# Interleaving the first query products with the paired modulation loop, with related moves of PSUM use, context transposes and value stores

A Trainium2 kernel in Tile, reviewed for correctness before it was run.

## The reference

~~~python
import math
import jax, jax.numpy as jnp
from jax import lax
import numpy as np
D_MODEL = 1024
BATCH = 1
SEQ = 1024
DEPTH = 2
GRID_W = 64
CTX_LEN = 256
EPS = 1e-6
ROPE_THETA = 10000.0
Q_BLOCK = 128
FOURIER_WIDTH = D_MODEL // 4
FOURIER_GROUPS = 4
FOURIER_GROUP_DIM = FOURIER_WIDTH // FOURIER_GROUPS
DIFF_WIDTH = D_MODEL - FOURIER_WIDTH
DIFF_HEAD_DIM = 64
DIFF_V_DIM = 2 * DIFF_HEAD_DIM
DIFF_HEADS = DIFF_WIDTH // DIFF_V_DIM
IN_WIDTH_EVEN = 3 * DIFF_WIDTH + FOURIER_WIDTH
ATTN_SCALE = DIFF_HEAD_DIM ** -0.5
LAMBDA_STD = 0.1
CONV_WIDTH = 31
D_FF = -(-8 * D_MODEL // (3 * 256)) * 256
kernel_name = 'hybrid_diff_fourier_conformer_dit'
def rmsnorm(x, g):
    x32 = x.astype(jnp.float32)
    y = x32 * lax.rsqrt(jnp.mean(x32 * x32, axis=-1, keepdims=True) + EPS)
    return (y * g.astype(jnp.float32)).astype(x.dtype)
def layernorm(x, g, b):
    x32 = x.astype(jnp.float32)
    mu = jnp.mean(x32, axis=-1, keepdims=True)
    xc = x32 - mu
    y = xc * lax.rsqrt(jnp.mean(xc * xc, axis=-1, keepdims=True) + EPS)
    return (y * g.astype(jnp.float32) + b.astype(jnp.float32)).astype(x.dtype)
def modulate(h, shift, scale):
    return h * (1 + scale) + shift
def axial_rope_tables(rows_n):
    row = jnp.repeat(jnp.arange(rows_n, dtype=jnp.float32), GRID_W)
    col = jnp.tile(jnp.arange(GRID_W, dtype=jnp.float32), rows_n)
    axis_dim = DIFF_HEAD_DIM // 2
    inv_freq = ROPE_THETA ** (-jnp.arange(0, axis_dim, 2, dtype=jnp.float32) / axis_dim)
    ang = jnp.concatenate([row[:, None] * inv_freq, col[:, None] * inv_freq], axis=-1)
    return jnp.cos(ang), jnp.sin(ang)
def apply_rope(x, cos, sin):
    x1, x2 = jnp.split(x, 2, axis=-1)
    c = cos[:, None, :].astype(x.dtype)
    s = sin[:, None, :].astype(x.dtype)
    return jnp.concatenate([x1 * c - x2 * s, x1 * s + x2 * c], axis=-1)
def rope_heads(q, cos, sin):
    B, S, H, two, d = q.shape
    return apply_rope(q.reshape(B, S, H * two, d), cos, sin).reshape(q.shape)
def diff_attend(q, k, v, lam):
    s = jnp.einsum('bqhcd,bkhcd->bhcqk', q, k, preferred_element_type=jnp.float32) * ATTN_SCALE
    p = jax.nn.softmax(s, axis=-1)
    a = p[:, :, 0] - lam * p[:, :, 1]
    return jnp.einsum('bhqk,bkhe->bqhe', a.astype(v.dtype), v)
def fourier_groups(f, w):
    B, T, _ = f.shape
    fg = f.reshape(B, T, FOURIER_GROUPS, FOURIER_GROUP_DIM).astype(jnp.float32)
    z = jnp.fft.fft2(fg, axes=(1, 3), norm='ortho').real.astype(f.dtype)
    return jnp.einsum('btgc,gce->btge', z, w).reshape(B, T, FOURIER_WIDTH)
def split_proj(u):
    B, T, _ = u.shape
    q, k, v, f = jnp.split(u, [DIFF_WIDTH, 2 * DIFF_WIDTH, 3 * DIFF_WIDTH], axis=-1)
    return (q.reshape(B, T, DIFF_HEADS, 2, DIFF_HEAD_DIM),
            k.reshape(B, T, DIFF_HEADS, 2, DIFF_HEAD_DIM),
            v.reshape(B, T, DIFF_HEADS, DIFF_V_DIM),
            f)
def merge_heads(o, f, subln_g, fourier_w, w_out, lambda_init):
    B, T = o.shape[:2]
    o = (rmsnorm(o, subln_g) * (1.0 - lambda_init)).reshape(B, T, DIFF_WIDTH)
    return jnp.concatenate([o, fourier_groups(f, fourier_w)], axis=-1) @ w_out
def diff_fourier_mixer(h_l, h_c, cos, sin, w_in, lq1, lk1, lq2, lk2, subln_g, fourier_w, w_out,
                       lambda_init, ctx_update):
    B, S, _ = h_l.shape
    q_l, k_l, v_l, f_l = split_proj(h_l @ w_in)
    q_c, k_c, v_c, f_c = split_proj(h_c @ w_in)
    q_l = rope_heads(q_l, cos, sin)
    k_l = rope_heads(k_l, cos, sin)
    lam = (jnp.exp(jnp.sum(lq1.astype(jnp.float32) * lk1.astype(jnp.float32)))
           - jnp.exp(jnp.sum(lq2.astype(jnp.float32) * lk2.astype(jnp.float32))) + lambda_init)
    k_all = jnp.concatenate([k_c, k_l], axis=1)
    v_all = jnp.concatenate([v_c, v_l], axis=1)
    n_blk = S // Q_BLOCK
    q_blocks = jnp.moveaxis(q_l.reshape(B, n_blk, Q_BLOCK, DIFF_HEADS, 2, DIFF_HEAD_DIM), 1, 0)
    o = lax.map(lambda qb: diff_attend(qb, k_all, v_all, lam), q_blocks)
    o_l = jnp.moveaxis(o, 0, 1).reshape(B, S, DIFF_HEADS, DIFF_V_DIM)
    y_l = merge_heads(o_l, f_l, subln_g, fourier_w, w_out, lambda_init)
    y_c = None
    if ctx_update:
        y_c = merge_heads(diff_attend(q_c, k_c, v_c, lam), f_c, subln_g, fourier_w, w_out, lambda_init)
    return y_l, y_c
def depthwise_conv(u, w):
    return lax.conv_general_dilated(
        u, w[:, None, :].astype(u.dtype), window_strides=(1,),
        padding=[(CONV_WIDTH // 2, CONV_WIDTH // 2)],
        dimension_numbers=('NWC', 'WIO', 'NWC'), feature_group_count=u.shape[-1])
def conformer_conv(h, pw1_w, pw1_b, dw_w, dw_b, ln_g, ln_b, pw2_w, pw2_b):
    a, g = jnp.split(h @ pw1_w + pw1_b, 2, axis=-1)
    u = a * jax.nn.sigmoid(g)
    u = depthwise_conv(u, dw_w) + dw_b
    u = jax.nn.silu(layernorm(u, ln_g, ln_b))
    return u @ pw2_w + pw2_b
def swiglu(h, w1, w3, w2):
    return (jax.nn.silu(h @ w1) * (h @ w3)) @ w2
def setup_inputs(seed: int = 0) -> dict:
    key = jax.random.key(seed)
    ks = iter(jax.random.split(key, 32))
    n_even = (DEPTH + 1) // 2
    n_odd = DEPTH // 2
    f32 = jnp.float32
    def nrm(shape):
        return jax.random.normal(next(ks), shape, f32)
    def w(shape, fan_in):
        return nrm(shape) * fan_in ** -0.5
    def gain(shape):
        return 1.0 + 0.05 * nrm(shape)
    def bias(shape):
        return 0.02 * nrm(shape)
    D = D_MODEL
    return {
        'x': nrm((BATCH, SEQ, D)),
        'c': nrm((BATCH, D)),
        'ctx': nrm((BATCH, CTX_LEN, D)),
        'c_ctx': nrm((D,)),
        'ada_w': w((DEPTH, D, 6 * D), D),
        'ada_b': bias((DEPTH, 6 * D)),
        'mix_norm_g': gain((DEPTH, D)),
        'ffn_norm_g': gain((DEPTH, D)),
        'ffn_w1': w((DEPTH, D, D_FF), D),
        'ffn_w3': w((DEPTH, D, D_FF), D),
        'ffn_w2': w((DEPTH, D_FF, D), D_FF),
        'ev_w_in': w((n_even, D, IN_WIDTH_EVEN), D),
        'ev_lambda_q1': LAMBDA_STD * nrm((n_even, DIFF_HEAD_DIM)),
        'ev_lambda_k1': LAMBDA_STD * nrm((n_even, DIFF_HEAD_DIM)),
        'ev_lambda_q2': LAMBDA_STD * nrm((n_even, DIFF_HEAD_DIM)),
        'ev_lambda_k2': LAMBDA_STD * nrm((n_even, DIFF_HEAD_DIM)),
        'ev_subln_g': gain((n_even, DIFF_V_DIM)),
        'ev_fourier_w': w((n_even, FOURIER_GROUPS, FOURIER_GROUP_DIM, FOURIER_GROUP_DIM), FOURIER_GROUP_DIM),
        'ev_w_out': w((n_even, D, D), D),
        'od_pw1_w': w((n_odd, D, 2 * D), D),
        'od_pw1_b': bias((n_odd, 2 * D)),
        'od_dw_w': w((n_odd, CONV_WIDTH, D), CONV_WIDTH),
        'od_dw_b': bias((n_odd, D)),
        'od_ln_g': gain((n_odd, D)),
        'od_ln_b': bias((n_odd, D)),
        'od_pw2_w': w((n_odd, D, D), D),
        'od_pw2_b': bias((n_odd, D)),
        'final_g': gain((D,)),
    }
def reference(x, c, ctx, c_ctx, ada_w, ada_b, mix_norm_g, ffn_norm_g, ffn_w1, ffn_w3, ffn_w2,
              ev_w_in, ev_lambda_q1, ev_lambda_k1, ev_lambda_q2, ev_lambda_k2, ev_subln_g,
              ev_fourier_w, ev_w_out, od_pw1_w, od_pw1_b, od_dw_w, od_dw_b, od_ln_g, od_ln_b,
              od_pw2_w, od_pw2_b, final_g):
    S = x.shape[1]
    ROWS = S // GRID_W
    cos, sin = axial_rope_tables(ROWS)
    silu_c = jax.nn.silu(c)
    silu_cc = jax.nn.silu(c_ctx)
    xc = ctx
    for i in range(DEPTH):
        j = i // 2
        even = i % 2 == 0
        ctx_update = any(k % 2 == 0 for k in range(i + 1, DEPTH))
        read_ctx = even or ctx_update
        mod_l = jnp.split((silu_c @ ada_w[i] + ada_b[i])[:, None, :], 6, axis=-1)
        h_l = modulate(rmsnorm(x, mix_norm_g[i]), mod_l[0], mod_l[1])
        mod_c = None
        h_c = None
        if read_ctx:
            mod_c = jnp.split((silu_cc @ ada_w[i] + ada_b[i])[None, None, :], 6, axis=-1)
            h_c = modulate(rmsnorm(xc, mix_norm_g[i]), mod_c[0], mod_c[1])
        if even:
            lambda_init = 0.8 - 0.6 * math.exp(-0.3 * i)
            y_l, y_c = diff_fourier_mixer(h_l, h_c, cos, sin, ev_w_in[j], ev_lambda_q1[j], ev_lambda_k1[j],
                                          ev_lambda_q2[j], ev_lambda_k2[j], ev_subln_g[j], ev_fourier_w[j],
                                          ev_w_out[j], lambda_init, ctx_update)
        else:
            conv_args = (od_pw1_w[j], od_pw1_b[j], od_dw_w[j], od_dw_b[j], od_ln_g[j], od_ln_b[j],
                         od_pw2_w[j], od_pw2_b[j])
            y_l = conformer_conv(h_l, *conv_args)
            y_c = conformer_conv(h_c, *conv_args) if ctx_update else None
        x = x + mod_l[2] * y_l
        x = x + mod_l[5] * swiglu(modulate(rmsnorm(x, ffn_norm_g[i]), mod_l[3], mod_l[4]),
                                  ffn_w1[i], ffn_w3[i], ffn_w2[i])
        if ctx_update:
            xc = xc + mod_c[2] * y_c
            xc = xc + mod_c[5] * swiglu(modulate(rmsnorm(xc, ffn_norm_g[i]), mod_c[3], mod_c[4]),
                                        ffn_w1[i], ffn_w3[i], ffn_w2[i])
    return rmsnorm(x, final_g)
_drawn_inputs = setup_inputs
def setup_inputs(seed=0):
    import zlib
    import numpy as np
    out = dict(_drawn_inputs(seed))
    spreads = {}
    factors = {'ev_lambda_q1': 3.104,
     'ev_lambda_q2': 8.0,
     'ev_lambda_k2': 2.751,
     'od_pw1_b': 8.0,
     'od_dw_b': 7.302,
     'od_ln_g': 3.695,
     'od_ln_b': 8.0,
     'od_pw2_b': 6.006}
    for name, (base, spread) in spreads.items():
        noise = np.random.default_rng([zlib.crc32(name.encode()), seed]).standard_normal(out[name].shape)
        drawn = base * np.exp(spread * noise) if base else spread * noise
        out[name] = __import__('jax').numpy.asarray(drawn.astype(out[name].dtype))
    for name, factor in factors.items():
        out[name] = (out[name] * factor).astype(out[name].dtype)
    return out
~~~

## The kernel before

This version passed the check below.

Parts that the change does not touch are left out, as marked.

~~~python
import itertools
from contextlib import ExitStack
import numpy as np
import concourse.bass as bass
import concourse.tile as tile
from concourse import mybir
from concourse._compat import with_exitstack
from concourse.masks import make_identity
F32 = mybir.dt.float32
F32R = mybir.dt.float32r
AF = mybir.ActivationFunctionType
ALU = mybir.AluOpType
AX = mybir.AxisListType
PSUM = bass.MemoryType.PSUM
DRAM = bass.MemoryType.DRAM
P = 128
D = 1024
KT = 8
T = 1024
CT = 256
NK = T + CT
HF = 512
DFF = 2816
NFF = DFF // P
HEADS = 6
EPS = 1e-6
LAM0 = 0.2
SCALE = 0.125
TAPS = 31
PAD = 15
NS = 4
NPA, NPB = 11, 10
NDEF = 5
HOLD = 2
CELLS = ((0, 0), (1, 0), (2, 0), (0, 1), (3, 0), (4, 0), (1, 1), (5, 0), (2, 1), (6, 0), (7, 0)) + tuple((j, 1) for j in range(3, 8))
LOWT = (0, 2)
HOLB = 1
RES = 2
SIG = 0.9
NMP = 0
STEPD = ((0, 1, 1, 2, 3, 4, 5), (0, 1, 1, 1, 2, 2, 2))
NFILL = ({0: 2, 1: 2}, {0: 1, 1: 1, 2: 3}, {3: 9}, {0: 2, 1: 2})
LOWF = tuple(range(4, 20))
LNL = (1, 1, 1, 0, 1, 0, 1, 0)
NEG, NEF = 3, 3
POSB = (0, 1, 2)
NUA = 4
NPR = 3
FQ = (0, 2)
KPQ = 3
MLO = ((1, 0, 1, 0, 1, 0, 1, 0), (1, 0, 1, 0, 1, 0, 1, 0))
ADN = (2, 3, 2, 3, 2, 0)
@with_exitstack
def trunk_kernel(ctx: ExitStack, tc: tile.TileContext, I, out):
    nc = tc.nc
    V, S, G, PE = nc.vector, nc.scalar, nc.gpsimd, nc.tensor
    const = ctx.enter_context(tc.tile_pool(name="const", bufs=1))
    dram = ctx.enter_context(tc.tile_pool(name="dram", bufs=1, space=DRAM))
    hp = ctx.enter_context(tc.tile_pool(name="hp", bufs=8))
    wm = ctx.enter_context(tc.tile_pool(name="wm", bufs=3))
# ... lines 61 to 63 left out
    def hpair(h):
        p = [hp.tile([P, HF + (0 if h else 16)], F32R, tag=f"h{x}{h}", name=f"h{x}{h}") for x in "hl"]
# ... lines 66 to 69 left out
    NOSYNC = mybir.DependencyInfo(mybir.DependencyClass.NoSync, mybir.DependencyReason.DATA)
    def chained(i):
        p = lastk.get(i.ins.engine)
        if p is not None:
            tc.add_manual_dep(i.ins, p, NOSYNC, reason="chained")
# ... lines 75 to 83 left out
    def split(src, tag, pool, shape, lo_eng=None):
        return split_to((pool.tile(shape, F32R, tag=tag + "h", name=tag + "h"),
                         pool.tile(shape, F32R, tag=tag + "l", name=tag + "l")), src, lo_eng)
    def mm3(ps, w, x, first, last):
        (wh, wl), (xh, xl) = w, x
        PE.matmul(ps, wh, xh, start=first, stop=False)
        PE.matmul(ps, wl, xh, start=False, stop=False)
        PE.matmul(ps, wh, xl, start=False, stop=last)
    def gemm(outs, ks, k_outer=False):
        ks = list(ks)
        if k_outer:
            for k in ks:
                for ps, w, x, done in outs:
                    mm3(ps, w(k), x(k), k == ks[0], k == ks[-1])
            for ps, w, x, done in outs:
                done(ps)
        else:
            for ps, w, x, done in outs:
                for k in ks:
                    mm3(ps, w(k), x(k), k == ks[0], k == ks[-1])
                done(ps)
    ident = const.tile([P, P], F32, name="ident")
    make_identity(nc, ident)
    ones = const.tile([P, P], F32, name="ones")
    V.memset(ones, 1.0)
    ones_r = const.tile([P, P], F32R, name="ones_r")
    V.tensor_copy(ones_r, ones)
    epsc = const.tile([P, 1], F32, name="epsc")
    V.memset(epsc, EPS)
    vc0 = const.tile([P, P], F32, name="vc0")
    vc1 = const.tile([P, 96], F32, name="vc1")
    dwc = const.tile([P, 2 * 124], F32, name="dwc")
    mod = const.tile([P, 2, 48], F32, name="mod")
    modc = const.tile([P, 16], F32, name="modc")
    ngc = const.tile([P, 32], F32, name="ngc")
    gm = const.tile([P, 4, KT], F32, name="gm")
    gmc = const.tile([P, KT], F32, name="gmc")
    sc = const.tile([P, 16], F32, name="sc")
    neglam = const.tile([P, 1], F32, name="neglam")
    sg = const.tile([P, 1], F32, name="sg")
    mask2 = const.tile([P, 2], F32, name="mask2")
    PW1B, DWB, LNG, LNB, PW2B, FING, CC, CCX, SUBG, LQ, LK = 0, 16, 24, 32, 40, 48, 56, 64, 72, 73, 74
    ada_w = I["ada_w"]
    mcol = lambda l, m, j: mod[:, l, m * 8 + j:m * 8 + j + 1]
    gcol = lambda i: (lambda j: gm[:, i, j:j + 1])
    scol = lambda l, m: (lambda j: mcol(l, m, j))
    def ada_half(l, m, c5, svec, raw, pool, psp, store):
        acc = pool.tile([P, HF], F32, tag="acc", name="acc")
# ... lines 132 to 144 left out
        ps = psp()
        PE.matmul(ps, ones_r, hi, start=True, stop=False)
        PE.matmul(ps, ones_r, lo, start=False, stop=True)
        a3 = acc.rearrange("p (o n) -> p o n", o=4)
        V.tensor_tensor(a3, ps.rearrange("p (o n) -> p o n", o=4),
# ... lines 150 to 153 left out
    def sumsq_pe(tiles, n, pool, ps):
        for i, t in enumerate(tiles):
            sq = pool.tile([P, n], F32, tag="nsq", name="nsq", bufs=NS)
            S.activation(sq, t, AF.Square)
            PE.matmul(ps[:, :n], ones, sq, start=(i == 0), stop=(i == len(tiles) - 1))
    def neg_rstd(acc, n, inv, pool, ps):
        if acc is not None:
            PE.matmul(ps[:, :n], ones, acc, start=True, stop=True)
        y0 = pool.tile([P, n], F32, tag="ny0", name="ny0")
        kp(S.activation(y0, ps[:, :n], AF.Abs_reciprocal_sqrt, bias=epsc, scale=inv))
        y2 = pool.tile([P, n], F32, tag="nsq", name="ny2", bufs=NS)
# ... lines 165 to 169 left out
    def sumsq(tiles, n, pool):
        acc = None
        for t in tiles:
            sq = pool.tile([P, n], F32, tag="nsq", name="nsq", bufs=NS)
            S.activation(sq, t, AF.Square)
            if acc is None:
                acc = pool.tile([P, n], F32, tag="nacc", name="nacc")
                first = sq
            elif first is not None:
                V.tensor_tensor(acc, first, sq, op=ALU.add)
                first = None
            else:
                V.tensor_tensor(acc, acc, sq, op=ALU.add)
        return acc
    def modulated(t, y, g, s, n, pool, pair, lo_eng=None):
        a = pool.tile([P, n], F32, tag="nsq", name="na", bufs=NS)
# ... lines 186 to 193 left out
    def modulate_half(xt, h, y, gc, sc_, pool, m=0):
        return [modulated(xt[j][h], y, gc(j), sc_(j), HF, pool, hpair(h), V if MLO[m][j] else G) for j in range(KT)]
    def norm_half(xt, h, gc, sc_, pool, ps, between=None):
        acc = sumsq([xt[j][h] for j in range(KT)], HF, pool)
# ... lines 198 to 201 left out
    xd = dram.tile([KT, P, T], F32, name="xd")
    qd = dram.tile([3, 2, 2, P, T], F32, name="qd")
    kd = dram.tile([3, 2, 2, P, NK], F32, name="kd")
    vd = dram.tile([HEADS, P, 10, P], F32, name="vd")
    fd = dram.tile([2, P, T], F32, name="fd")
    md = dram.tile([2, P, 256], F32, name="md")
    pd = dram.tile([16, P, KT, P], F32, name="pd")
# ... lines 209 to 211 left out
    def table(n, pool, bufs):
        t = tabs[n] = pool.tile([P, 2, 2, 258], F32R, tag="tb", name="tb", bufs=bufs)
        G.dma_start(out=t.rearrange("p i v n -> p (i v n)"), in_=I["dft"][n // 4, n % 4])
    qp = None
    def load_qk(h):
        g, hl = h // 2, h % 2
        q = [[qp.tile([P, 2, HF], F32R, tag=f"q{v}", name=f"q{v}") for v in range(2)] for _ in range(2)]
        kk = qp.tile([P, 2, NK], F32R, tag="kk", name="kk")
        rows = slice(hl * 64, hl * 64 + 64)
        for half in range(2):
            for v in range(2):
                for a in range(2):
                    for dup in range(2):
                        nc.sync.dma_start(out=q[half][v].bitcast(F32)[dup * 64 + a * 32:dup * 64 + a * 32 + 32],
                                          in_=qd[g, a, v, rows].rearrange("(c r) t -> r c t", c=2)[:, :, sl(half)])
                    if half == 0:
                        nc.sync.dma_start(out=kk.bitcast(F32)[v * 64 + a * 32:v * 64 + a * 32 + 32],
                                          in_=kd[g, a, v, rows].rearrange("(c r) t -> r c t", c=2))
        return q, kk
    with ExitStack() as ph:
        psg = ph.enter_context(tc.tile_pool(name="ps_a", bufs=6, space=PSUM))
        pss = ph.enter_context(tc.tile_pool(name="ps_s", bufs=2, space=PSUM))
        w2p = ph.enter_context(tc.tile_pool(name="wp_a", bufs=3))
        newps = lambda: psg.tile([P, HF], F32, tag="ps", name="ps")
        smps = lambda: pss.tile([P, HF], F32, tag="pq", name="pq")
        cnt = [0]
        def raw4():
            cnt[0] += 1
            pool = wm if cnt[0] % 2 else w2p
            return pool.tile([P, 4, 256], F32, tag="wr", name="wr", bufs=2)
        w_in = I["w_in"]
        def w_pair(c0, perm, pools=(w2p, wm)):
            res = []
            for kk in range(2):
# ... lines 246 to 249 left out
                hi = pool.tile(shp, F32R, tag="wh", name="wh")
                lo = pool.tile(shp, F32R, tag="wl", name="wl")
# ... lines 252 to 262 left out
            return res
        def wk(w, k, c):
            hi, lo = w[k // 4]
            return hi[:, k % 4, c], lo[:, k % 4, c]
        ld = {}
        def pair_load(p):
            res = []
            for m in range(2):
                for kk in range(2):
                    aw = xtp.tile([P, 4, 256], F32, tag="aw", name="aw", bufs=4)
# ... lines 273 to 278 left out
        def pair_pe(p, aw):
            ps = newps()
# ... lines 281 to 284 left out
            row = xtp.tile([2, HF], F32, tag="row", name="row", bufs=1)
            S.copy(row, ps[0:2, :])
            ps = smps()
            for i in range(4):
                PE.transpose(out=ps[:, 2 * i:2 * i + 2], in_=row[:, i * P:(i + 1) * P], identity=ident[0:2, 0:2])
# ... lines 290 to 292 left out
        def tok_rstd(ss, n, pool):
            y = pool.tile([P, 3, n], F32, tag="yc", name="yc", bufs=2)
# ... lines 295 to 299 left out
        H = [[None] * KT, [None] * KT]
        HC = [None] * KT
        with ExitStack() as st:
            xtp = st.enter_context(tc.tile_pool(name="xtp", bufs=8))
            nw = st.enter_context(tc.tile_pool(name="nw0", bufs=1))
            vr = xtp.tile([P, 2, P], F32, tag="row", name="vr", bufs=1)
            nc.sync.dma_start(out=vr[:, 0, :], in_=I["vecs0"])
            nc.sync.dma_start(out=vr[:75, 1, :], in_=I["vecs1"])
            ps = smps()
            PE.transpose(out=ps[:, 0:128], in_=vr[:, 0, :], identity=ident)
            PE.transpose(out=ps[:, 128:128 + 75], in_=vr[:75, 1, :], identity=ident[:75, :75])
# ... lines 311 to 316 left out
            XT = [[None, None] for _ in range(KT)]
            Y = [None, None]
            W = [[None, None], [None, None]]
# ... lines 320 to 326 left out
            def x_half(h, xr):
                ss = nw.tile([P, 3, 4], F32, name=f"ss{h}")
                for q in range(4):
                    for i in range(2):
                        sq = nw.tile([P, HF], F32, tag="nsq", name="sq", bufs=NS)
                        S.activation(sq, xr[q][:, sl(i)], AF.Square, accum_out=ss[:, i, q:q + 1])
                V.tensor_tensor(ss[:, 2], ss[:, 0], ss[:, 1], op=ALU.add)
                for j in range(KT):
                    ps = newps()
                    for q in range(4):
                        PE.transpose(out=ps[:, q * P:(q + 1) * P], in_=xr[q][:, j * P:(j + 1) * P], identity=ident)
                    t = xtp.tile([P, HF], F32, tag=f"xt{h}", name=f"xt{h}")
                    (V.tensor_copy if j % 2 == 0 else S.copy)(t, ps)
                    XT[j][h] = t
                y = tok_rstd(ss[:, 2], 4, nw)
                dy = nw.tile([P, HF], F32, tag="nsq", name="dy", bufs=NS)
                for q in range(4):
                    V.tensor_scalar(dy[:, q * P:(q + 1) * P], ident, y[:, q:q + 1], None, op0=ALU.mult)
                ps = smps()
                PE.matmul(ps, ones, dy, start=True, stop=True)
                Y[h] = nw.tile([P, HF], F32, name=f"y{h}")
                S.copy(Y[h], ps)
# ... lines 349 to 352 left out
            def w_split(g, kk, raw, lo_eng):
                pool = wm if kk else w2p
                hi = pool.tile([P, 4, 2, 4, 32], F32R, tag="wh", name="wh")
                lo = pool.tile([P, 4, 2, 4, 32], F32R, tag="wl", name="wl")
# ... lines 357 to 361 left out
            def modulate_pair(p):
                V.scalar_tensor_tensor(gm[:, 0, 2 * p:2 * p + 2], mod[:, 0, 8 + 2 * p:10 + 2 * p], 1.0, ngc[:, 2 * p:2 * p + 2],
                                       op0=ALU.add, op1=ALU.mult)
                for j in (2 * p, 2 * p + 1):
                    for h in range(2):
                        H[h][j] = modulated(XT[j][h], Y[h], gm[:, 0, j:j + 1], mcol(0, 0, j), HF, nw, hpair(h))
# ... lines 368 to 387 left out
            with tc.issue_after(ld["i"].ins):
                for j in range(KT):
                    for h in range(2):
                        nc.sync.dma_start(out=xd[j, :, sl(h)], in_=XT[j][h])
        hcp = ph.enter_context(tc.tile_pool(name="hcp", bufs=17))
        rps = ph.enter_context(ExitStack())
        nw = rps.enter_context(tc.tile_pool(name="nw1", bufs=1))
        rp = rps.enter_context(tc.tile_pool(name="rp", bufs=3))
        adp = rps.enter_context(tc.tile_pool(name="adp", bufs=1))
        ada4 = lambda: adp.tile([P, 4, 256], F32, tag="aw", name="aw", bufs=2)
        cosT = rp.tile([P, T], F32, name="cosT", bufs=1)
        sinT = rp.tile([P, T], F32, name="sinT", bufs=1)
        nc.sync.dma_start(out=cosT, in_=I["cosT"])
        nc.sync.dma_start(out=sinT, in_=I["sinT"])
        def rope_store(psA, psB, h, dst, g):
            cs, sn = cosT[:, sl(h)], sinT[:, sl(h)]
            t = [rp.tile([P, HF], F32, tag=f"t{i}", name=f"t{i}", bufs=2 - i % 2) for i in range(4)]
# ... lines 405 to 410 left out
            for a, x in ((0, t[0]), (1, t[2])):
                hi, lo = split(x, "r", rp, [P, HF])
                nc.sync.dma_start(out=dst[g, a, 0, :, sl(h)], in_=hi.bitcast(F32))
                nc.sync.dma_start(out=dst[g, a, 1, :, sl(h)], in_=lo.bitcast(F32))
        def qk_outs(w, dst, g, halves=(0, 1)):
            outs = []
            for h in halves:
                pst = {}
                for a in range(2):
                    pst[a] = newps()
                    def done(_, h=h, a=a, pst=pst):
                        if a == 1:
                            rope_store(pst[0], pst[1], h, dst, g)
                    outs.append((pst[a], lambda k, a=a: wk(w, k, slice(a * P, (a + 1) * P)), lambda k, h=h: H[h][k], done))
            return outs
        def ctx_k(w, g):
            for a in range(2):
                ps = newps()
                for k in range(KT):
                    mm3(ps[:, :CT], wk(w, k, slice(a * P, (a + 1) * P)), HC[k], k == 0, k == KT - 1)
                hi, lo = split(ps[:, :CT], "r", rp, [P, CT], lo_eng=V)
                nc.sync.dma_start(out=kd[g, a, 0, :, T:], in_=hi.bitcast(F32))
                nc.sync.dma_start(out=kd[g, a, 1, :, T:], in_=lo.bitcast(F32))
        gemm(qk_outs(W[0], qd, 0) + qk_outs(W[1], qd, 1, (0,)), range(KT), k_outer=True)
        gemm(qk_outs(W[1], qd, 1, (1,)), range(KT))
        wq2 = w_pair(512, True)
        wf = w_pair(2304, False)
        vr = nw.tile([P, 2, P], F32, tag="pre", name="vr2", bufs=2)
        for i in range(2):
            nc.sync.dma_start(out=vr[:124, i, :], in_=I["dww"][i * 124:(i + 1) * 124, :])
        ps = smps()
        for i in range(2):
            PE.transpose(out=ps[:, i * 124:(i + 1) * 124], in_=vr[:124, i, :], identity=ident[:124, :124])
# ... lines 444 to 448 left out
        lp = nw.tile([P, 2], F32, tag="lp", name="lp")
        V.tensor_tensor(lp[:, 0:1], vc1[:, LQ:LQ + 1], vc1[:, LK:LK + 1], op=ALU.mult)
        V.tensor_scalar(mask2, mask2, lp[:, 0:1], None, op0=ALU.mult)
        ps = smps()
        PE.matmul(ps[:, 0:2], ones, mask2, start=True, stop=True)
        S.activation(lp, ps[:, 0:2], AF.Exp)
        V.scalar_tensor_tensor(neglam, lp[:, 1:2], -LAM0, lp[:, 0:1], op0=ALU.add, op1=ALU.subtract)
        for c in range(2):
            tb = nw.tile([P, 2, P], F32, tag="pre", name="tb", bufs=2)
            wf_ = nw.tile([P, 64], F32, tag="wf", name="wf")
# ... lines 459 to 461 left out
            m = nw.tile([P, 256], F32, tag="na", name="m", bufs=2)
            V.memset(m, 0.0)
            ps = smps()
            for i in range(2):
                PE.matmul(ps[:, i * 64:(i + 1) * 64], tb[:, i, :], wf_, start=True, stop=True)
            for i in range(2):
                V.tensor_copy(m[0:64, i * P:i * P + 64], ps[0:64, i * 64:(i + 1) * 64])
                V.tensor_copy(m[64:128, i * P + 64:i * P + 128], ps[64:128, i * 64:(i + 1) * 64])
            nc.sync.dma_start(out=md[c], in_=m)
        ss = nw.tile([P, 3, 2], F32, name="ssc")
        xc = []
        for q in range(2):
            t = raw4().rearrange("p k n -> p (k n)")
            nc.sync.dma_start(out=t, in_=I["ctx"][q * P:(q + 1) * P, :])
            for i in range(2):
                sq = rp.tile([P, HF], F32, tag="t0", name="sqc", bufs=2)
# ... lines 478 to 483 left out
        xct = []
        for j in range(KT):
            ps = smps()
            for q in range(2):
                PE.transpose(out=ps[:, q * P:(q + 1) * P], in_=xc[q][:, j * P:(j + 1) * P], identity=ident)
            t = hcp.tile([P, CT], F32, tag="hc", name="xct")
            S.copy(t, ps[:, :CT])
            xct.append(t)
        gemm(qk_outs(wq2, qd, 2), range(KT))
        wn = w_pair(768, True)
        outs = []
        for c in range(2):
            pf = [newps(), newps()]
            def fold(_, c=c, pf=pf):
                f2 = rp.tile([P, HF], F32, tag="t1", name="f2", bufs=1)
                S.copy(f2, pf[1])
                fe = rp.tile([P, HF], F32, tag="t0", name="fe", bufs=2)
                fo = rp.tile([P, HF], F32, tag="t2", name="fo", bufs=2)
# ... lines 502 to 507 left out
            for h in range(2):
                outs.append((pf[h], lambda k, c=c: wk(wf, k, slice(c * P, (c + 1) * P)), lambda k, h=h: H[h][k],
                             fold if h else (lambda _: None)))
        gemm(outs, range(KT))
        for c5 in range(2):
            ada_half(0, 2, c5, sc[:, 0:8], ada4, adp, smps, mod[:, 0])
        V.scalar_tensor_tensor(gmc, modc[:, 8:16], 1.0, ngc[:, 0:8], op0=ALU.add, op1=ALU.mult)
        for j in range(KT):
            a = nw.tile([P, CT], F32, tag="na", name="na", bufs=2)
            V.tensor_scalar(a, xct[j], gmc[:, j:j + 1], modc[:, j:j + 1], op0=ALU.mult, op1=ALU.add)
            HC[j] = split_to((hcp.tile([P, CT], F32R, tag="hc", name="hch"),
                              hcp.tile([P, CT], F32R, tag="hc", name="hcl")), a)
        for g in range(3):
            w, wn = wn, w_pair(768 + 256 * (g + 1), g < 2)
            gemm(qk_outs(w, kd, g), range(KT))
            ctx_k(w, g)
            for c5 in range(2):
                ada_half(0, 3 + g, c5, sc[:, 0:8], ada4, adp, smps, mod[:, 0])
        rps.close()
        qp = qps.enter_context(tc.tile_pool(name="qp", bufs=2, side="right", reuse_waits="tile"))
        heads = {0: load_qk(0)}
        fs = fst.enter_context(tc.tile_pool(name="fs", bufs=2, side="right", reuse_waits="tile"))
        fT = [fs.tile([P, T], F32, tag="fT", name="fT") for c in range(2)]
        M = [fs.tile([P, 256], F32, tag="m", name="m") for c in range(2)]
# ... lines 532 to 536 left out
        vtp = ph.enter_context(tc.tile_pool(name="vtp", bufs=3))
        for g in range(3):
            w, wn = wn, w_pair(1536 + 256 * (g + 1), False, (w2p if g == 0 else wm, wm)) if g < 2 else None
            for tt in range(10):
                ps = newps()
                for k in range(KT):
                    if tt < 8:
                        xh, xl = H[tt // 4][k]
                        c = slice((tt % 4) * P, (tt % 4 + 1) * P)
                    else:
                        xh, xl = HC[k]
                        c = slice((tt - 8) * P, (tt - 7) * P)
                    mm3(ps[:, :256], (xh[:, c], xl[:, c]), wk(w, k, slice(0, 256)), k == 0, k == KT - 1)
                t = vtp.tile([P, 256], F32, tag="vt", name="vt")
                S.copy(t, ps[:, :256])
                nc.sync.dma_start(out=vd[2 * g:2 * g + 2, :, tt, :].rearrange("h p e -> p h e"),
                                  in_=t.rearrange("p (h e) -> p h e", h=2))
    O = [[None] * KT, [None] * KT]
    V.scalar_tensor_tensor(gm[:, 1, :], mod[:, 0, 32:40], 1.0, ngc[:, 16:24], op0=ALU.add, op1=ALU.mult)
    with ExitStack() as ph:
        ps1 = ph.enter_context(tc.tile_pool(name="ps_f", bufs=8, space=PSUM, reuse_waits="tile"))
        ph.enter_context(fst)
        fp = ph.enter_context(tc.tile_pool(name="fp", bufs=1, reuse_waits="tile"))
        alt = fp.tile([1, 514], F32R, name="alt")
# ... lines 561 to 564 left out
        for tt in range(4):
            for c in range(2):
                ps = ps1.tile([P, HF], F32, tag="ps", name="psab")
                for i in range(2):
                    PE.matmul(ps[:, i * P:(i + 1) * P], fT[c][:, i * HF + tt * P:i * HF + (tt + 1) * P],
                              M[c][:, i * P:(i + 1) * P], start=True, stop=True)
                hi = fp.tile([P, 256], F32R, name=f"abh{tt}{c}")
                lo = fp.tile([P, 256], F32R, name=f"abl{tt}{c}")
                S.copy(hi, ps[:, :256])
                V.tensor_tensor(lo, ps[:, :256], hi.bitcast(F32), op=ALU.subtract)
                AB[tt, c] = (hi, lo)
        for c in range(2):
            ps = ps1.tile([P, HF], F32, tag="ps", name="psa2")
            PE.matmul(ps[0:1, 0:P], fT[c][:, HF:HF + 1], M[c][:, 0:P], start=True, stop=True)
            hi = fp.tile([1, P], F32R, name=f"a2h{c}")
            lo = fp.tile([1, P], F32R, name=f"a2l{c}")
# ... lines 581 to 583 left out
        EO = [[[None] * 2 for i in range(2)] for c in range(2)]
        for b in range(2):
            nt = 258 - 2 * b
            for c in range(2):
                for i in range(2):
                    EO[c][i][b] = ps1.tile([P, HF], F32, tag="ps", name="pse")
            for tt in range(4):
                t = tabs[b * 4 + tt]
                for c in range(2):
                    for i in range(2):
                        o, a = EO[c][i][b][:, 0:nt], [x[:, i * P:(i + 1) * P] for x in AB[tt, c]]
                        mm3(o, a, (t[:, i, 0, 0:nt], t[:, i, 1, 0:nt]), tt == 0, i == 1 and tt == 3)
                        if i == 0 and tt == 3:
                            for x in range(2):
                                PE.matmul(o, A2[c][x], alt[:, b * 258:b * 258 + nt], start=False, stop=(x == 1))
        for c in range(2):
            E = fp.tile([P, 514], F32, tag="E", name="E", bufs=2)
            S.activation(E[:, 0:258], EO[c][0][0][:, 0:258], AF.Copy, scale=1.0 / 256)
            S.activation(E[:, 258:514], EO[c][0][1][:, 0:256], AF.Copy, scale=1.0 / 256)
            z = fp.tile([P, T], F32, tag="z", name="z", bufs=2)
# ... lines 604 to 609 left out
            for h in range(2):
                O[h][6 + c] = split_to(hpair(h), z[:, sl(h)])
    PS = {}
    ORD = [6, 7, 0, 1, 2, 3, 4, 5]
    turn = itertools.count()
    def psum_ring(name, bufs, **side):
        p = ctx.enter_context(tc.tile_pool(name=f"ps_{name}", bufs=bufs, space=PSUM, reuse_waits="tile", **side))
        PS.setdefault("g", []).extend([p] * bufs)
    newps = lambda: PS["g"][next(turn) % len(PS["g"])].tile([P, HF], F32, tag="ps", name="ps")
    smps = lambda: PS["s"].tile([P, HF], F32, tag="pq", name="pq")
    def wtile(src, shape, pair=None, lo_eng=None):
        raw = wm.tile(shape, F32, tag="wr", name="wr", bufs=2)
        nc.sync.dma_start(out=raw, in_=src)
        if pair is None:
            pair = (wm.tile(shape, F32R, tag="wh", name="wh"), wm.tile(shape, F32R, tag="wl", name="wl"))
# ... lines 625 to 627 left out
    with ExitStack() as ph:
        pss = ph.enter_context(ExitStack())
        psS = pss.enter_context(tc.tile_pool(name="psS", bufs=1, space=PSUM, side="right", reuse_waits="tile"))
        psT = ph.enter_context(tc.tile_pool(name="psT", bufs=2, space=PSUM, reuse_waits="tile"))
        psO = ph.enter_context(tc.tile_pool(name="psO", bufs=1, space=PSUM, reuse_waits="tile"))
        ap = ph.enter_context(tc.tile_pool(name="ap", bufs=3, reuse_waits="tile"))
        op = ph.enter_context(tc.tile_pool(name="op", bufs=2, reuse_waits="tile"))
        def load_v(h):
            vv = op.tile([P, 10, P], F32, tag="v", name="vv")
            nc.sync.dma_start(out=vv, in_=vd[h])
            return vv
        tc.keep_in_program_order(S.preload_act_table_set("natural_log_exp_and_others"))
        units = [(h, qt) for h in range(HEADS) for qt in range(8)]
        vh = {0: load_v(0)}
        U = {}
# ... lines 643 to 653 left out
        def tr(u, g):
            k0, n = (0, 4, 8)[g], (4, 4, 2)[g]
            ps = psT.tile([P, HF], F32, tag="ps", name="pst")
# ... lines 657 to 659 left out
        def ev(u, g):
            k0, n = (0, 4, 8)[g], (4, 4, 2)[g]
            if u // 2 not in pairs:
                pairs[u // 2] = {"aT": ap.tile([P, 10, 256], F32, tag="aT", name="aT", bufs=2)}
# ... lines 664 to 666 left out
        def av(pr, part):
            x = pairs[pr]
            if part == 0:
                x["o"] = psO.tile([P, 256], F32, tag="o", name="o")
# ... lines 671 to 673 left out
        STEPS = ("ps", "v", "ln", "sq", "t", "y", "o")
        def step(kind, hf):
            if kind == "ps":
                hf["ps"] = psT.tile([P, HF], F32, tag="ps", name="psn")
                keep(PE.matmul(hf["ps"], ones, hf["sq"], start=True, stop=True))
            elif kind == "v":
                hf["v"] = op.tile([P, HF], F32, tag="ov", name="ov")
                keep(S.activation(hf["v"], hf["ps"], AF.Identity, bias=epsc, scale=1.0 / P))
            elif kind == "ln":
                hf["y0"] = op.tile([P, HF], F32, tag="oy0", name="oy0", bufs=1)
                keep(S.activation(hf["y0"], hf["v"], AF.Ln))
                keep(S.activation(hf["y0"], hf["y0"], AF.Exp, scale=-0.5))
            elif kind == "sq":
                hf["y2"] = op.tile([P, HF], F32, tag="osq", name="oy2", bufs=1)
# ... lines 688 to 692 left out
            elif kind == "o":
                keep(V.scalar_tensor_tensor(hf["ot"], hf["ot"], sg, hf["v"], op0=ALU.mult, op1=ALU.mult))
                hi, lo = hpair(hf["half"])
                keep(S.copy(hi, hf["ot"]))
                keep(G.tensor_tensor(lo, hf["ot"], hi.bitcast(F32), op=ALU.subtract))
                O[hf["half"]][hf["h"]] = (hi, lo)
        OUT, OW, FILL = [], [], []
        def fill(n):
            for _ in range(min(n, len(FILL))):
                j, k = FILL.pop(0)
                if k == ORD[0]:
                    OW.append(wcols(I["w_out"], j * P))
                    OUT.append(newps())
                (wh, wl), (xh, xl) = OW[j], O[0][k]
                for n, (w, x) in enumerate(((wh, xh), (wl, xh), (wh, xl))):
                    keep(PE.matmul(OUT[j], w[:, k, :], x, start=(k == ORD[0] and n == 0), stop=(k == ORD[-1] and n == 2)))
        NU = len(units)
        ok = lambda u: 0 <= u < NU
        for i in range(NU + 11):
# ... lines 712 to 716 left out
            if ok(i):
# ... lines 718 to 721 left out
                for n in ("mm", "mc", "mx", "lm", "lc"):
                    x[n] = ap.tile([P, 2], F32, tag=n, name=n)
                x["p"] = [ap.tile([P, NK], F32, tag=f"p{c}", name=f"p{c}", bufs=3 - c) for c in range(2)]
                x["s"] = [psS.tile([P, T], F32, tag=f"s{c}", name=f"s{c}") for c in range(2)]
                x["sx"] = psS.tile([P, 2, CT], F32, tag="sx", name="sx")
# ... lines 727 to 736 left out
            if i >= 6 and i % 2 == 0 and ok(i - 6):
                pr = (i - 6) // 2
                h, qt = units[2 * pr]
                if pr % 2 == 0:
                    ot = op.tile([P, HF], F32, tag="ot", name="ot", bufs=3)
# ... lines 742 to 744 left out
                if pr % 2 == 1:
                    cur["sq"] = op.tile([P, HF], F32, tag="osq", name="osq", bufs=1)
# ... lines 747 to 754 left out
            if ok(i - 1):
                y = U[i - 1]
                r = y["r"] = ap.tile([P, 2], F32, tag="r", name="r")
# ... lines 758 to 795 left out
    xa = ctx.enter_context(tc.tile_pool(name="xa", bufs=8))
    nw = ctx.enter_context(tc.tile_pool(name="nw2", bufs=1))
    XT = [[None, None] for _ in range(KT)]
    def load_x(h, pool):
        for j in range(KT):
            t = pool.tile([P, HF], F32, tag="acc", name=f"xt{h}")
            nc.sync.dma_start(out=t, in_=xd[j, :, sl(h)])
            XT[j][h] = t
    def flush(ps, j, h, gate):
        kp(V.scalar_tensor_tensor(XT[j][h], ps, gate, XT[j][h], op0=ALU.mult, op1=ALU.add))
    def out_half(wsrc, xs, h, gate, ks, js=range(KT)):
        for j in js:
            w = wcols(wsrc, j * P)
# ... lines 809 to 812 left out
    GROUPS = [4, 4, 4, 4, 3, 3]
    class FFN:
# ... lines 815 to 819 left out
        def gate(self, f, h, ps):
            pool = self.up[h]
            uh, ul = self.U[f, h] = (pool.tile([P, HF], F32R, tag="uh", name="uh"), pool.tile([P, HF], F32R, tag="ul", name="ul"))
            s = nw.tile([P, HF], F32, tag="nsq", name="us", bufs=NS)
# ... lines 824 to 832 left out
        def w2(self, g, j):
            f0, n = sum(GROUPS[:g]), GROUPS[g]
            return I["w2"][self.l, f0 * P:(f0 + n) * P, j * P:(j + 2) * P].rearrange("(k p) n -> p k n", p=P), (P, n, 256)
        def stage2(self, g, halves, flushed=None, c=slice(0, HF), after=None):
            f0, n = sum(GROUPS[:g]), GROUPS[g]
            for j in range(0, KT, 2):
# ... lines 839 to 868 left out
    def prep(src, shape=(P, KT, P)):
        raw = wm.tile(list(shape), F32, tag="wr", name="wr", bufs=2)
        nc.sync.dma_start(out=raw, in_=src)
        def go(lo_eng=None):
            return split_to((wm.tile(list(shape), F32R, tag="wh", name="wh"), wm.tile(list(shape), F32R, tag="wl", name="wl")), raw, lo_eng)
        return go
    col = lambda w, c0: w[:, c0:c0 + P].rearrange("(k p) n -> p k n", p=P)
    def prod(outs, k_outer=False, ks=range(KT)):
        seq = [(o, k) for k in ks for o in outs] if k_outer else [(o, k) for o in outs for k in ks]
        for (ps, w, x), k in seq:
            mm3(ps, (w[0][:, k, :], w[1][:, k, :]), x[k], k == 0, k == KT - 1)
    ND = KT - NDEF
    HB = HF + PAD + 1
    HALF = ((0, HF), (HF, T))
    LATE = ((0, 264), (264, HB))
# ... lines 884 to 889 left out
    HH = [None, None]
    HW = []
    def pw1_pair(c):
        raw, wh, wl = (wm.tile([P, KT, P], t, tag=n, name=n, **k) for n, t, k in
# ... lines 894 to 908 left out
    PS["s"] = ctx.enter_context(tc.tile_pool(name="pq", bufs=1, space=PSUM, reuse_waits="tile"))
    def ring_more():
        st = ctx.enter_context(ExitStack())
        PS["g"] += [st.enter_context(tc.tile_pool(name="ps_b2", bufs=3, space=PSUM, reuse_waits="tile"))] * 3
        return st
    more = ring_more()
    accb = ctx.enter_context(tc.tile_pool(name="accb", bufs=8, side="right"))
    with ExitStack() as ph:
        load_x(0, xa)
        load_x(1, accb)
        up = ph.enter_context(tc.tile_pool(name="up0", bufs=10))
        adp = ph.enter_context(tc.tile_pool(name="adp2", bufs=1))
        ada4 = lambda: adp.tile([P, 4, 256], F32, tag="aw", name="aw", bufs=2)
        F = FFN(0, (up, up))
# ... lines 923 to 944 left out
        ACB = []
        def flushed(j):
            if True:
                sq = nw.tile([P, HF], F32, tag="nsq", name="sqb", bufs=NS)
                S.activation(sq, XT[j][1], AF.Square)
                if j == 0:
                    ACB.append(nw.tile([P, HF], F32, tag="naccb", name="accb"))
# ... lines 952 to 964 left out
    UP = T + 2 * PAD
    gb = const.tile([P, KT], F32, name="gb")
    VH = [None, None]
    acca = ctx.enter_context(ExitStack())
    acca_p = acca.enter_context(tc.tile_pool(name="acca", bufs=8, side="right"))
    cst = ctx.enter_context(ExitStack())
    cp = cst.enter_context(tc.tile_pool(name="cp", bufs=2))
    psc = cst.enter_context(tc.tile_pool(name="psc", bufs=3, space=PSUM, reuse_waits="tile"))
    mean = cp.tile([P, P], F32, name="mean", bufs=1)
    V.memset(mean, 1.0 / D)
    ACC = [acca_p.tile([P, HF], F32, tag="acc", name="acc") for _ in range(KT)]
    UT = [[None, None] for _ in range(KT)]
    tap = lambda i, j: dwc[:, i * 8 + j:i * 8 + j + 1]
    win = lambda j, h, i: UT[j][h][:, i:i + HF]
    SM = [None, None]
    csum = lambda j, h: ACC[j][h] if isinstance(ACC[j], list) else ACC[j]
    keep = tc.keep_in_program_order
    NPL = (NPA, NPB)
    TDVE, TAGAIN, TPOOL = 0.66, 0.13, 1.34
# ... lines 984 to 992 left out
    def dve_taps(j, h):
# ... lines 994 to 996 left out
        def first():
            c["ps"] = psc.tile([P, HF], F32, tag="cs", name="cs")
# ... lines 999 to 1006 left out
        def end():
# ... lines 1008 to 1012 left out
            if j == 1:
                SM[h] = cp.tile([P, HF], F32, tag=f"sm{h}", name="sm", bufs=1)
# ... lines 1015 to 1020 left out
    def pool_taps(j, h):
        i0 = 0 if low(j, h) else TAPS - NPL[h]
        def op(i):
            if i == 1:
                S.activation(csum(j, h), win(j, h, i0), AF.Copy, scale=tap(i0, j))
            pr = cp.tile([P, HF], F32, tag="pr", name="pr", bufs=NPR)
# ... lines 1027 to 1088 left out
    def pw1_done(j, a, b, order):
        ps = [PS1.pop((j, a, b, i)) for i in range(2)]
        s = nw.tile([P, HF], F32, tag="nsq", name="sig", bufs=NS)[:, 0:b - a]
# ... lines 1092 to 1099 left out
    MU = []
# ... lines 1101 to 1108 left out
    def ln_first(mu):
        ps = newps()
        for j in range(KT):
            a = ACC[j][0]
            keep(V.tensor_tensor(a, a, mu, op=ALU.subtract))
            sq = nw.tile([P, HF], F32, tag="nsq", name="nsq", bufs=NS)
# ... lines 1115 to 1117 left out
    def ln_center(h, mu):
        sqs = []
        for j in range(KT):
            a = ACC[j][h]
            keep(V.tensor_tensor(a, a, mu, op=ALU.subtract))
            sq = nw.tile([P, HF], F32, tag="nsq", name="nsq", bufs=NS)
            S.activation(sq, a, AF.Square)
            sqs.append(sq)
            if j == 2:
                t = cp.tile([P, HF], F32, tag=f"sm{h}", name="lsq", bufs=1)
# ... lines 1128 to 1136 left out
    def ln_apply(h, y, at={}):
        VH = [hpair(h) for _ in range(KT)]
# ... lines 1139 to 1151 left out
    def pw2_half(h, VH, w, after, each=None):
        w = list(w)
        nsq = {}
        acc = nw.tile([P, HF], F32, tag="nacc", name="nacc")
# ... lines 1156 to 1161 left out
        for j in range(KT):
# ... lines 1163 to 1179 left out
            nsq[j] = nw.tile([P, HF], F32, tag="nsq", name="nsq", bufs=NS)
# ... lines 1181 to 1184 left out
    def norm_apply(h, y, amid=None):
        H = [hpair(h) for _ in range(KT)]
        A = {}
        for j in range(KT + 1):
            if j == KT and amid is not None:
                amid()
            if j < KT:
                a = A[j] = nw.tile([P, HF], F32, tag="nsq", name="na", bufs=NS)
# ... lines 1193 to 1205 left out
    def u_tiles(j):
        while j >= NUA and (j - NUA, 0) not in drained:
            dve_op(chain(True))
        ua, ub = UT[j] = [cp.tile([P, HF + 2 * PAD + 1 - x], F32, tag=f"u{x}", name=f"u{x}", bufs=(NUA, 8)[x]) for x in range(2)]
# ... lines 1210 to 1263 left out
    ACC[:] = [[ACC[j], accb.tile([P, HF], F32, tag="acc", name="acc")] for j in range(KT)]
# ... lines 1265 to 1283 left out
    VH = ln_apply(0, y, {KT: lambda: step(chained)})
# ... lines 1285 to 1292 left out
    upa = ctx.enter_context(tc.tile_pool(name="upa", bufs=4, side="right", reuse_waits="tile"))
    F = FFN(1, (upa, None))
# ... lines 1295 to 1302 left out
    def unit_weights(lo=None):
# ... lines 1304 to 1306 left out
        elif units:
            wn[:] = [prep(*F.w2(*units[0][1:]))(lo)]
    def unit(k_outer=False, between=None, nxt=True, each=None):
        u, w = units.pop(0), list(wn)
        ps = [newps(), newps()]
# ... lines 1312 to 1365 left out
    VH = ln_apply(1, y)
# ... lines 1367 to 1380 left out
    F.up = (upa, ctx.enter_context(tc.tile_pool(name="upb", bufs=5, reuse_waits="tile")))
    with ExitStack() as ph:
        fo = ph.enter_context(tc.tile_pool(name="fo", bufs=2, reuse_waits="tile"))
        grow = fo.tile([P, D], F32, name="grow", bufs=1)
        nc.sync.dma_start(out=grow, in_=I["final_g"].broadcast_to([P, D]))
        V.tensor_scalar(grow, grow, -1.0, None, op0=ALU.mult)
        def final(h, q):
            ss = fo.tile([P, 4], F32, tag="ss", name="ss", bufs=4)
            pst = []
            for jj in range(2):
# ... lines 1391 to 1393 left out
                sq = nw.tile([P, HF], F32, tag="nsq", name="fsq", bufs=NS)
# ... lines 1395 to 1401 left out
            for jj in range(2):
                ot = fo.tile([P, HF], F32, tag="fot", name="fot", bufs=4)
# ... lines 1404 to 1414 left out
def _tables():
    col = np.tile(np.arange(64, dtype=np.float32), 16)
# ... lines 1417 to 1419 left out
    cosT = np.tile(np.cos(ang).astype(np.float32).T, (4, 1))
    sinT = np.tile(np.sin(ang).astype(np.float32).T, (4, 1))
# ... lines 1422 to 1454 left out
def kernel(**inputs):
# ... lines 1456 to 1460 left out
    for k, v in arr.items():
        feeds[f"in_{k}_dram"] = v
        aps[k] = nc.dram_tensor(f"in_{k}_dram", v.shape, mybir.dt.from_np(v.dtype), kind="ExternalInput").ap()
    out = nc.dram_tensor("out_0_dram", (T, D), F32, kind="ExternalOutput").ap()
# ... lines 1465 to 1469 left out
~~~

## The change

The first six query accumulators are now fed two K-tiles at a time inside the loop that produces each pair of modulated activations, so TensorE works while later modulation columns are still being computed. The later modulation rows move to the small PSUM ring, because the main ring is filled by the six open accumulators. The low halves of the modulated tiles are shared between VectorE and GpSimd. The third query group runs ahead of the context transposes, and the value stores are issued from the ScalarE queue to relieve the Sync queue.

~~~diff
--- before.py
+++ after.py
@@ -276,9 +276,9 @@
             return res
         def pair_view(t, p):
             return t[:, 0:16].rearrange("p (m j) -> p m j", m=2)[:, :, 2 * p:2 * p + 2]
         def pair_pe(p, aw):
-            ps = newps()
+            ps = newps() if p < 2 else smps()
             for m in range(2):
                 for k in range(KT):
                     PE.matmul(ps[0:2, m * 256:(m + 1) * 256], sc[:, k:16:8], aw[m * 2 + k // 4][:, k % 4, :],
                               start=(k == 0), stop=(k == KT - 1))
@@ -363,9 +363,17 @@
                 V.scalar_tensor_tensor(gm[:, 0, 2 * p:2 * p + 2], mod[:, 0, 8 + 2 * p:10 + 2 * p], 1.0, ngc[:, 2 * p:2 * p + 2],
                                        op0=ALU.add, op1=ALU.mult)
                 for j in (2 * p, 2 * p + 1):
                     for h in range(2):
-                        H[h][j] = modulated(XT[j][h], Y[h], gm[:, 0, j:j + 1], mcol(0, 0, j), HF, nw, hpair(h))
+                        H[h][j] = modulated(XT[j][h], Y[h], gm[:, 0, j:j + 1], mcol(0, 0, j), HF, nw, hpair(h), V if h else G)
+            first = [(newps, g, h, a) for g, h in ((0, 0), (0, 1), (1, 0)) for a in range(2)]
+            def products(ks):
+                for k in ks:
+                    for i, (ps, g, h, a) in enumerate(first):
+                        if k == 0:
+                            ps = newps()
+                            first[i] = (ps, g, h, a)
+                        mm3(ps, wk(W[g], k, slice(a * P, (a + 1) * P)), H[h][k], k == 0, k == KT - 1)
             xr = x_load(0)
             x_half(0, xr)
             pair_pe(0, pair_load(0))
             xr = x_load(1)
@@ -384,8 +392,10 @@
                 modulate_pair(p)
                 if p == 1:
                     for g in range(2):
                         w_split(g, 1, raws[g], V)
+                products(range(2 * p - 2, 2 * p))
+            products(range(6, 8))
             with tc.issue_after(ld["i"].ins):
                 for j in range(KT):
                     for h in range(2):
                         nc.sync.dma_start(out=xd[j, :, sl(h)], in_=XT[j][h])
@@ -430,9 +440,10 @@
                     mm3(ps[:, :CT], wk(w, k, slice(a * P, (a + 1) * P)), HC[k], k == 0, k == KT - 1)
                 hi, lo = split(ps[:, :CT], "r", rp, [P, CT], lo_eng=V)
                 nc.sync.dma_start(out=kd[g, a, 0, :, T:], in_=hi.bitcast(F32))
                 nc.sync.dma_start(out=kd[g, a, 1, :, T:], in_=lo.bitcast(F32))
-        gemm(qk_outs(W[0], qd, 0) + qk_outs(W[1], qd, 1, (0,)), range(KT), k_outer=True)
+        for i in range(0, 6, 2):
+            rope_store(first[i][0], first[i + 1][0], first[i][2], qd, first[i][1])
         gemm(qk_outs(W[1], qd, 1, (1,)), range(KT))
         wq2 = w_pair(512, True)
         wf = w_pair(2304, False)
         vr = nw.tile([P, 2, P], F32, tag="pre", name="vr2", bufs=2)
@@ -480,17 +491,17 @@
         V.tensor_tensor(ss[:, 2], ss[:, 0], ss[:, 1], op=ALU.add)
         yc = tok_rstd(ss[:, 2], 2, nw)
         for q in range(2):
             V.tensor_scalar(xc[q], xc[q], yc[:, q:q + 1], None, op0=ALU.mult)
+        gemm(qk_outs(wq2, qd, 2), range(KT))
         xct = []
         for j in range(KT):
             ps = smps()
             for q in range(2):
                 PE.transpose(out=ps[:, q * P:(q + 1) * P], in_=xc[q][:, j * P:(j + 1) * P], identity=ident)
             t = hcp.tile([P, CT], F32, tag="hc", name="xct")
             S.copy(t, ps[:, :CT])
             xct.append(t)
-        gemm(qk_outs(wq2, qd, 2), range(KT))
         wn = w_pair(768, True)
         outs = []
         for c in range(2):
             pf = [newps(), newps()]
@@ -548,9 +559,9 @@
                         c = slice((tt - 8) * P, (tt - 7) * P)
                     mm3(ps[:, :256], (xh[:, c], xl[:, c]), wk(w, k, slice(0, 256)), k == 0, k == KT - 1)
                 t = vtp.tile([P, 256], F32, tag="vt", name="vt")
                 S.copy(t, ps[:, :256])
-                nc.sync.dma_start(out=vd[2 * g:2 * g + 2, :, tt, :].rearrange("h p e -> p h e"),
+                nc.scalar.dma_start(out=vd[2 * g:2 * g + 2, :, tt, :].rearrange("h p e -> p h e"),
                                   in_=t.rearrange("p (h e) -> p h e", h=2))
     O = [[None] * KT, [None] * KT]
     V.scalar_tensor_tensor(gm[:, 1, :], mod[:, 0, 32:40], 1.0, ngc[:, 16:24], op0=ALU.add, op1=ALU.mult)
     with ExitStack() as ph:
~~~

## The check

The check is the build for the chip, then a run in the instruction-level simulator with its race detector on. The run must end, and the outputs must be finite and agree with the reference within bounds. The ways it can end:

A. it passes
B. a data race: two accesses to the same memory (SBUF, PSUM or DRAM) that nothing orders, a PSUM bank conflict among them
C. a semaphore race: a wait that different increments can meet, or an increment or clear that is not ordered with a wait and can change what the wait sees
D. deadlock or hang: instructions wait on each other for ever, whether the build finds the cycle, the simulator stops, or the run times out
E. NaN or inf turns up in an output or on the way
F. wrong values: finite, but they differ from the reference by more than the check allows
G. a read of memory that was never written or still holds another tile's data, or an access out of bounds
H. the build refuses the kernel: no space, an operand or instruction that the hardware rules do not allow, or a check of the builder such as low-precision accumulation
I. the chip stops the program with an error

## The review, before the run

**PSUM slots (highest risk).** `psg` has 6 slots of `[P, HF]` fp32, which is 2 KiB or one bank each. `pss` has 2, so all 8 banks are used. `products` takes six `newps()` tiles at `k == 0` and holds them until the three `rope_store` calls.
- Any `newps()` first written in between would wait for ever.
- - The other visible users of that ring are `x_half` (eight tiles per half, four transposes into each), `pair_pe`, the `gemm` outputs, `ctx_k` and the value loop.
- Both halves of `XT` are needed by the first `modulate_pair`, so both `x_half` calls precede the products.
- `pair_pe(0)` and `pair_pe(1)` still use `newps`. Pair 1 must precede `modulate_pair(1)`, and its bank is freed by `S.copy(row, ps[0:2, :])`, so the sixth accumulator gets a slot.
- Pairs 2 and 3 use `smps()`. Each needs one tile for the row and one for the transposes, and two slots cover that.
- The next `newps` comes from `gemm(qk_outs(W[1], qd, 1, (1,)), ...)`, after the `rope_store` calls that release the six.

**Accumulation groups.** Each of the six groups owns a whole bank, so a `start=True` cannot clear another group's written bits. The Trainium skill's PSUM page describes that clearing as bank-wide per quadrant. In `pair_pe` the two column groups share a bank, but `m` is the outer loop, so the first group is complete before the second starts. `mm3(..., k == 0, k == KT - 1)` opens at 0 and closes at 7. The order of sums per bank is unchanged.

**Trip coverage.** `pair_pe(0, ...)` stands outside the loop, so the loop evidently runs p = 1, 2, 3. The calls cover k = 0–1, 2–3, 4–5, then `products(range(6, 8))`, each k once. At trip p the tiles read are `H[h][2p-2]` and `H[h][2p-1]`, written by `modulate_pair(p - 1)`. The last call reads pair 3. A loop starting at 0 would index -2, but the shape of the code argues against it.

**Weights.** `wk` selects `w[k // 4]`. K-tiles 0–3 need the first half, which should be split before the loop (those lines are not shown). K-tiles 4–7 need `w_split(g, 1, ...)`, run at p = 1, while k = 4 is first read at p = 3.

**List handling.** `first[i] = (ps, g, h, a)` replaces the function placeholder at k = 0, and later trips read the tile. `rope_store(first[i][0], first[i + 1][0], first[i][2], qd, first[i][1])` passes a = 0, a = 1, h, destination, g. This matches the old `done` closure for (0,0), (0,1), (1,0).

**Pool lifetime.** The accumulators come from `psg` and the weights from `wm`/`w2p`, none of which close with `st`. `rope_store` allocates from `rp` after `st` closes, as before. Those tiles wait on the `XT` stores, which do not depend on the rope work.

**Split engine.** `V if h else G` lands on `lo_eng`, the position `modulate_half` already uses. It is the same subtraction with operands at the same start partition.

**Moved gemm.** The third query group needs only `wq2`, `H` and four `newps` slots. `xc` keeps two raw slots slightly longer. The next raw loads, in `w_pair(768, True)`, still come after the transposes. The 17 `hc` slots peak at 16.

**Value stores.** `nc.scalar.dma_start` is a hardware-generated plain copy, legal on that queue by the skill's DMA page. `t` is written by `S.copy` on the same engine, but the framework emits the completion wait. `vd` is a pool tile, so `load_v` on Sync waits for the writers. The three `vt` slots are released by DMA completion, which needs no later ScalarE work.

**SBUF and numerics.** No tile is added and the arithmetic is identical.

**Least trusted place:** the six held banks across the partly hidden loop, where one unseen `newps()` would deadlock the build.

Chances: A 88%, B 2%, C 1%, D 4%, E 0.5%, F 1.5%, G 1%, H 1.5%, I 0.5%.

Forecast: A

## The result

The version passed the check. It also gave the right result on a Trainium2 chip.

## Which parts matter

Each of these was run through the same check:

- the change without its part at lines 280 to 280 (from `ps = newps()`) of the kernel before: deadlocked ("DeadlockException: Deadlock detected! / Tile aw_560 (needed by I-561, InstDMACopy from kernel.py::273) is waiting for a slot of tag 'aw' (without tag= or offset=, a tile's tag is its name) of pool 'xtp' (bufs=4); all of that tag's slots are held by aw_437, aw_439, aw_441, aw_443. / Tile ps_534 (needed by I-535, InstMatmult from kernel.py::283) is waiting for a slot of tag 'ps' (without tag= or offset=, a tile's tag is its name) of pool 'ps_a' (bufs=6); all of that tag's slots are held by ps_492, ps_496, ps_500, ps_504, ps_508, ps_512.")
- the change without its part at lines 492 to 552 (from `gemm(qk_outs(wq2, qd, 2), range(KT))`) of the kernel before: passed the check

## Why

**The six held banks.** This is the place the runs decide. Pool `ps_a` has `bufs=6`. At `k == 0`, `products` runs `ps = newps()` six times, and each accumulator stays open until its k = 7 product and its `rope_store`. In code order these six tiles come first, a later `pair_pe` comes next, and the last products and the `rope_store` calls come after that.

With line 280 put back to `ps = newps()`, the build stopped: "Tile ps_534 (needed by I-535, InstMatmult from kernel.py::283) is waiting for a slot of tag 'ps'". The holders were ps_492, ps_496, ps_500, ps_504, ps_508 and ps_512.

The numbers can be counted out. The step of four is one tile plus the three matmuls of `mm3`. Six such groups at k = 0 fill 492 to 515, and eighteen matmuls at k = 1 fill 516 to 533. So ps_534 is the first tile requested after the first `products` call, and line 283 lies in `pair_pe`. In the version that passed, a `pair_pe` with p < 2 would still ask this ring at the same point and meet the same six holders. The waiting call is therefore taken to be p = 2.

It is a cycle and not a delay. The blocked call supplies modulation columns for a later pair of K-tiles. Without them `modulate_pair` cannot write `H[h][k]` for that pair. The six accumulators then never receive their later products, and no bank is released.

The other reported wait, on aw_560, follows from this one. Tile ps_534, sixteen matmuls, the row, its copy, another tile and four transposes reach 557, so aw_560 belongs to a later `pair_load`. The four held `aw` slots fit the weights that the blocked matmuls have yet to read.

`newps() if p < 2 else smps()` breaks the cycle. Pool `ps_s` holds none of the six, and its slots return after `S.copy(row, ps[0:2, :])` and after the transposes are read out. Writing `p < 3` would return p = 2 to the full ring (not run).

**Open sums.** `k == 0` and `k == KT - 1` are global indices, so splitting the loop into calls neither restarts nor closes a group early. On the chip, a start at the first k of each call would overwrite the partial sums and give wrong values (not run). Dropping `products(range(6, 8))` would leave out a quarter of the contraction (not run).

**Index pairing.** `first[i] = (ps, g, h, a)` carries the tile to later calls. The three `rope_store` calls pass a = 0, a = 1, h, `qd`, g. Swapping h and g would put the store of (0, 1) in another half and group (not run).

**Second gemm and value stores.** Leaving out the part at lines 492 to 552 passed. Those lines hold the old call `gemm(qk_outs(wq2, qd, 2), range(KT))` and the `vd` store. The new call is inserted before line 492, so on a literal reading that run had both calls, the second storing the same values again. Either way, the move of the `vd` store to `nc.scalar` is not needed for the pass.

**Not settled.** The `V if h else G` choice, the insertion of the gemm before the context transposes and the `rope_store` replacement were not run apart. No timing is shown, so any gain in speed is open.

## On a chip

Two engines that touch one PSUM bank and quadrant at the same moment on silicon raise an error and can get wrong data, as the Trainium skill's page "PSUM — Partial Sum Buffer" says. The check counts a PSUM bank conflict as a data race, and the version passed it. The result also reports a right answer on a Trainium2 chip and names no error, which agrees with that for the run made; no chip timing is shown.

## The review in hindsight

The forecast was right. The deciding step was the count of six slots against six open accumulators, together with the remark that pairs 2 and 3 use `smps()`. The run with line 280 put back confirms it: the tool names pool `ps_a`, its six holders and a matmul from line 283 as the waiter. The review's least trusted place, where "one unseen newps() would deadlock the build", is where that run failed.

One step was thin. The review wrote "Any `newps()` first written in between would wait for ever" without giving the reason. A full ring can also be a mere delay. What makes it permanent is that `pair_pe` produces the columns for `modulate_pair`, whose `H[h][k]` the open accumulators still need. The printed parts of `pair_pe`, `modulate_pair` and `products` point to that chain before any run, though the lines in which `pair_pe` stores the columns are left out.

The loop range was inferred, not seen. The tile numbers in the deadlock message fit it: there is room for exactly two K-tiles between the first accumulator and the next tile.

## What to carry to other kernels

When a change opens accumulators earlier and holds them across other work, count the ring's slots and list every tile first written from that ring before the accumulators are released. If that work also produces an operand that the accumulators still need, a full ring is a cycle, and one small allocation is enough to stop the build. Move that allocation to a ring that holds none of the open sums, and keep the start and stop flags tied to the whole contraction and not to each piece of the loop.
